# A change to a kernel

A Trainium2 kernel in raw Bass. Each change is traced through the code before it is run; then its result is given, and at the end why.

## The inputs

From the reference program:

~~~python
D_MODEL = 1024
BATCH = 1
SEQ = 512
DEPTH = 1
DEC_BATCH = 8
DEC_SEQ = 8
PAST_LEN = 256
PAGE_SIZE = 128
D_A = 512
CONV_W = 31
N_HEADS = 8
N_KV = 2
GROUP = N_HEADS // N_KV
HEAD_DIM = 64
D_ATT = N_HEADS * HEAD_DIM
N_IDX_HEADS = 4
D_IDX = 64
TOPK_MAX = 256
N_BUCKETS = 32
MAX_DIST = 128
Q_BLOCK = 128
D_C = 512
N_CGROUPS = 8
CHUNK = 128
N_EXPERTS = 16
N_GROUPS = 4
EXPERTS_PER_GROUP = N_EXPERTS // N_GROUPS
TOP_K_EXPERTS = 2
D_EXPERT = 512
ALPHA = (2 * DEPTH) ** 0.25
BETA = (8 * DEPTH) ** -0.25
LN_EPS = 1e-5
SPLIT_SIZES = [2 * D_A, D_ATT, N_KV * HEAD_DIM, N_KV * HEAD_DIM, N_IDX_HEADS * D_IDX, D_IDX, N_IDX_HEADS, 2 * D_C, 3 * D_MODEL]
SPLIT_OFFSETS = [int(o) for o in np.cumsum(SPLIT_SIZES)[:-1]]
D_IN = int(sum(SPLIT_SIZES))
kernel_name = "hybrid_conv_dsa_gmlp_moe_step"
~~~

The reference program's inputs, by name, type and shape:

~~~text
x_prompt: float32 [1, 512, 1024]
x_sample: float32 [8, 8, 1024]
cache_k: float32 [1, 20, 128, 2, 64]
cache_v: float32 [1, 20, 128, 2, 64]
cache_kidx: float32 [1, 20, 128, 64]
state_conv: float32 [1, 8, 30, 512]
page_table: int32 [8, 2]
c_prompt: float32 [1, 1024]
c_sample: float32 [8, 1024]
w_ada: float32 [1, 1024, 6144]
b_ada: float32 [1, 6144]
w_in: float32 [1, 1024, 6212]
b_in: float32 [1, 6212]
conv_k: float32 [1, 31, 512]
conv_b: float32 [1, 512]
lnA_g: float32 [1, 512]
lnA_b: float32 [1, 512]
lnC_g: float32 [1, 512]
lnC_b: float32 [1, 512]
w_s: float32 [1, 8, 128, 128]
b_s: float32 [1, 8, 128]
w_pa: float32 [1, 512, 1024]
w_pb: float32 [1, 512, 1024]
w_pc: float32 [1, 512, 1024]
w_o: float32 [1, 1024, 1024]
ln1_g: float32 [1, 1024]
ln1_b: float32 [1, 1024]
ln2_g: float32 [1, 1024]
ln2_b: float32 [1, 1024]
rel_table: float32 [32, 8]
w_router: float32 [1024, 16]
router_bias: float32 [16]
w_e_gate: float32 [1, 16, 1024, 512]
w_e_up: float32 [1, 16, 1024, 512]
w_e_down: float32 [1, 16, 512, 1024]
~~~

## The kernel

This version passes the check below. Parts that the changes do not touch are left out, as marked.

~~~python
import math
from contextlib import ExitStack
import numpy as np
import concourse.bass as bass
from concourse import mybir
F32 = mybir.dt.float32
I32 = mybir.dt.int32
ALU = mybir.AluOpType
ACT = mybir.ActivationFunctionType
AX = mybir.AxisListType
P = 128
D = 1024
KT = D // P
SEQ, NB, ST = 512, 8, 8
NS = NB * ST
NTOK = SEQ + NS
NT = 5
# ... lines 18 to 20 left out
DA, CW = 512, 31
# ... lines 22 to 25 left out
NE, NG, DE = 16, 4, 512
TOPK_P, TOPK_S = 128, 66
ALPHA = 2.0 ** 0.25
EPS = 1e-5
SLEN = 640
TABLE_END = 511
NEG, REPL, SELD = -1e30, -3e38, -2e38
# ... lines 33 to 38 stand in the diff
FIRST = [sum(NB_AT[:i]) for i in range(NE + 1)]
NBLK = FIRST[NE]
MIN_CAP = BLK * min(BLOCKS_OF)
MORE = -(-(NTOK - MIN_CAP) // TS)
TILES = -(-NBLK * BLK // TS)
NOV = 10
NHI = TILES + NOV
FAR_ROWS = TILES * TS
SLOTS = NHI * TS
FAR = 65536.0
C_A, C_AG, C_Q, C_K, C_V, C_QI, C_KI, C_WI, C_U, C_VV, C_G = 0, 512, 1024, 1536, 1664, 1792, 2048, 2112, 2116, 2628, 3140
# ... lines 50 to 56 stand in the diff
SLOT = 4096
GATED_AT = SLOT + SLOT // 2
A_CON = 0
A_RING = K_N
A_MG = A_RING + 3 * SLOT
A_HT = A_MG + 8 * NTOK
# ... lines 63 to 84 left out
A_SM = A_GT + 4 * HALF + 70
# ... lines 86 to 103 left out
A_QM = A_KTS + NB * PAST
A_VP = A_QM + 2 * (NB * P + P)
# ... lines 106 to 112 stand in the diff
A_H2 = A_R + 2 * D
A_H2T = A_H2 + 2 * D
A_RO = A_H2T + D
assert A_VP + 16 * P <= A_QK and A_HOT + 4 * P + 60 <= A_AE and A_RO + 1119 + R_ALL <= A_SM and SLEN <= NT * 512
A_G = A_BC
A_HG = A_G + 2 * D
A_DOWN3 = A_XR
A_HE = A_XR
A_HET = A_HE + 2 * DE
# ... lines 122 to 134 stand in the diff
        plan += [("acc", 2 * g, 0, 6), ("adp", g + 1), ("acc", 2 * g + 1, 0, 3), ("mT", g + 1), ("mod", g + 1), ("acc", 2 * g + 1, 3, 6)]
    plan += [("acc", 6, 0, 6)]
# ... lines 137 to 243 left out
class Steps:
    def __init__(self, eng, sem):
        self.eng, self.sem, self.n = eng, sem, 0
    def done(self, ins):
        ins.then_inc(self.sem, 1)
        self.n += 1
        return self.n
    def need(self, n=None):
        self.eng.wait_ge(self.sem, self.n if n is None else n)
    def link(self, ins):
        self.done(ins)
        self.need()
def build(nc, I, O, con_d, oh_d):
    tab_d = nc.dram_tensor("tables", [8, P, SLEN], F32).ap()
# ... lines 258 to 269 stand in the diff
        v = arena[:, at:at + n]
        if len(dims) == 2:
            v = v.rearrange("p (a b) -> p a b", b=dims[1])
        elif len(dims) == 3:
            v = v.rearrange("p (a b c) -> p a b c", b=dims[1], c=dims[2])
        elif len(dims) == 4:
            v = v.rearrange("p (a b c d) -> p a b c d", b=dims[1], c=dims[2], d=dims[3])
        return v
    con = V(A_CON, K_N)
    ident = con[:, K_ID:K_ID + P]
# ... lines 280 to 290 left out
    UN, VN = V(A_UN, NT, 512), V(A_VN, NT, 512)
    QT, KTT, QIT, KIT = V(A_QK, NC, NTOK), V(A_QK + 4 * NTOK, NTOK), V(A_QK + 5 * NTOK, 2, NTOK), V(A_QK + 7 * NTOK, NTOK)
    WS, BD, VA = V(A_WS, NCG, P), V(A_BD, NCG, NB, ST), V(A_VA, NT, P)
    PAR, PARH = V(A_PAR, NR), V(A_PAR + NR, NR)
# ... lines 295 to 297 left out
    BM, LP, PTT = V(A_BM, 2, 512), V(A_LP, 2, 512), V(A_PT, 2, 512)
    GT, PJ = V(A_GT, 2, HALF), V(A_GT + 2 * HALF, 2, HALF)
    sm = lambda o, n: arena[:, A_SM + o:A_SM + o + n]
    WI, MX8, STAT, MV, RSTD, NEGM, RSUM, RINV = sm(0, 20), sm(20, 8), sm(28, 12), sm(40, 2), sm(42, 1), sm(43, 2), sm(45, 2), sm(47, 2)
    VEPS, HALFN, BS2 = sm(49, 1), sm(50, 1), sm(51, 8)
# ... lines 303 to 318 left out
    X1, XR, R, H2, H2T = V(A_X1, NT, D), V(A_XR, 2, D), V(A_R, 2, D), V(A_H2, 2, D), V(A_H2T, KT, P)
# ... lines 320 to 322 left out
    SBUF_, SRES = V(r0 + 570, NT, 22), V(r0 + 680, NT, 22)
    RB, SUM5, SA, SB_, WGA, WGB = V(r0 + 790, 16), V(r0 + 806, 5), V(r0 + 811, 5), V(r0 + 816, 5), V(r0 + 821, 5), V(r0 + 826, 5)
# ... lines 325 to 349 stand in the diff
             "par": "T", "ck": "T", "ws": "T", "st": "T", "cT": "T", "mT": "T", "xT": "T", "xTs": "T", "kv": "T", "cvp": "T",
             "cvs": "T", "lnA1": "T", "lnA2": "T", "yc": "T", "pt": "T", "kit": "T", "kts": "T", "h2T": "T",
             "bd": "A", "oh": "A", "mix": "A", "dots": "A", "lg": "A", "pv": "A", "rt": "A", "cum": "A", "near": "A", "cnt": "A", "tk": None}
    ring_name = lambda key: "A" if key in EARLY[3:] else kinds[key[0]]
# ... lines 354 to 361 left out
    mm = Banks(banks[0:3], keys_of("M"), sem("mm_full"), [sem(f"mm_free{b}") for b in range(3)])
    tt = Banks(banks[3:5], keys_of("T"), sem("t_full"), [sem(f"t_free{b}") for b in range(2)])
    at = Banks(banks[5:8], keys_of("A"), sem("at_full"), [sem(f"at_free{b}") for b in range(3)])
# ... lines 365 to 375 left out
    whole_ring = arena[:, A_RING:A_RING + 3 * SLOT]
    wslot = lambda k: whole_ring[:, ring_at[k][0]:ring_at[k][0] + SLOT]
    def quarter_tiles(bank):
        return bank.rearrange("p (k n) -> p k n", n=P)
# ... lines 380 to 386 stand in the diff
    def each_further(eng, nov, one):
        with eng.If(nov > 0):
            with eng.Fori(0, NOV // 2) as i:
                for p in range(2):
                    with eng.If(nov > 2 * i + p):
                        one(2 * i + p, i, p)
    named = {}
    def ev(name):
        if name not in named:
            named[name] = sem(name)
        return named[name]
# ... lines 398 to 403 left out
    rows_of = lambda t: P if t < 4 else NS
# ... lines 405 to 505 left out
    def _(sp):
# ... lines 507 to 514 left out
        sp.dma_start(ints[0:1, I_PG:I_PG + 16], I["page_table"].rearrange("b g -> (b g)").unsqueeze(0)).then_inc(ev("page_ids"), 16)
# ... lines 516 to 522 left out
        def load_rows():
# ... lines 524 to 535 left out
            sp.dma_start(BC["lg"], I["ln1_g"].partition_broadcast(P)).then_inc(ev("rows_in"), 16)
            sp.dma_start(BC["lb"], I["ln1_b"].partition_broadcast(P)).then_inc(ev("rows_in"), 16)
        for _, what, n in sp_order:
            if what == "ring":
                if n < 2:
# ... lines 541 to 546 stand in the diff
                    sp.dma_start(W1[:, :, 128:132], w_in_cols(C_WI, C_WI + 4)).then_inc(ev("w132_in"), 16)
                load_weights(sp, n)
            elif what == "pages":
# ... lines 550 to 553 left out
                with sp.Fori(4 * n, 4 * n + 4) as g:
                    page = sp.value_load(ints[0:1, bass.ds(g, 1)], min_val=0, max_val=NPOOL - 1)
                    sp.dma_start(arena[:, bass.ds(g * P + A_KP, P)].rearrange("p (z d) -> p z d", z=2),
                                 I["cache_kidx"][0, bass.ds(page, 1)].rearrange("a s d -> (a s) d").unsqueeze(1).broadcast_to([P, 2, HD])).then_inc(ev("pages_in"), 16)
                    sp.dma_start(arena[:, bass.ds(g * P + A_VP, P)],
                                 I["cache_v"][0, bass.ds(page, 1)].rearrange("a s n d -> (a s) (n d)")).then_inc(ev("pages_in"), 16)
            elif what == "rows":
                load_rows()
            else:
                if n == 0:
                    sp.wait_ge(*tt.full(("kit", 3)))
                with sp.Fori(4 * n, 4 * n + 4) as g:
                    page = sp.value_load(ints[0:1, bass.ds(g, 1)], min_val=0, max_val=NPOOL - 1)
                    sp.dma_start(arena[:, bass.ds(g * P + A_KP, P)],
                                 I["cache_k"][0, bass.ds(page, 1)].rearrange("a s n d -> (a s) (n d)")).then_inc(ev("kpages_in"), 16)
        sp.wait_ge(ev("merged"), 48)
        sp.dma_start(WRT, I["w_router"].rearrange("(k p) e -> p k e", p=P)).then_inc(ev("router_in"), 16)
        sp.dma_start(RCON, con_d[:, K_N:K_ALL]).then_inc(ev("router_in"), 16)
        sp.dma_start(RB, I["router_bias"][0:1, :].partition_broadcast(P)).then_inc(ev("router_in"), 16)
# ... lines 573 to 584 left out
        sp.wait_ge(slot_out, rel[("wo", 1)])
        expert_weights(sp, 1, 3)
# ... lines 587 to 592 stand in the diff
            e = sp.value_load(ints[0:1, I_ORD + TURNS[i]:I_ORD + TURNS[i] + 1], min_val=0, max_val=NE - 1)
            z = 3 * (i % 2)
            sp.wait_ge(ev("hid_full"), FIRST[i - 1])
            if i == 9:
                sp.dma_start(BC2[:, 0, :], mod_d[0:1, 5 * D:6 * D].partition_broadcast(P)).then_inc(ev("rows2_in"), 16)
                sp.dma_start(BC2[0:NS, 1, :], bass.AP(mod_d.tensor, 6 * D + 5 * D, [[6 * D, NB], [0, ST], [1, D]])).then_inc(ev("rows2_in"), 16)
                sp.dma_start(BC2[:, 2, :], I["ln2_g"].partition_broadcast(P)).then_inc(ev("rows2_in"), 16)
                sp.dma_start(BC2[:, 3, :], I["ln2_b"].partition_broadcast(P)).then_inc(ev("rows2_in"), 16)
            expert_weights(sp, e, z)
            expert_weights(sp, e, z + 1)
            if i >= 3:
                sp.wait_ge(ev("dn_full"), FIRST[i - 2])
            else:
                sp.wait_ge(ev("weights_up"), 1)
            expert_down(sp, e, i % 3)
        sp.wait_ge(ev("further_known"), 1)
        nov = sp.value_load(ints[0:1, I_NOV:I_NOV + 1], min_val=0, max_val=NOV)
        def further_weights(s, i, p):
            e = sp.value_load(ints[0:1, bass.ds(s + I_E, 1)], min_val=0, max_val=NE - 1)
            sp.wait_ge(ev("hid_full"), s + (NBLK - 1))
            expert_weights(sp, e, 3 * p)
            expert_weights(sp, e, 3 * p + 1)
# ... lines 615 to 626 stand in the diff
        sp.wait_ge(ev("state_out"), 16)
        sp.wait_ge(ev("newv_out"), 16 * NT)
        sp.wait_ge(ev("vchunk_out"), 16)
    @block.gpsimd
    def _(pool):
        own = Steps(pool, ev("pool_own"))
        own.done(pool.memset(AE[:, :, 0:30], 0.0))
        own.done(pool.memset(HALFN, -0.5))
        def load_bada(n):
            if n >= 6:
                pool.wait_ge(ev("mod_row"), n - 5)
            pool.dma_start(bada_buf(n), I["b_ada"][:, 512 * n:512 * n + 512].partition_broadcast(9)).then_inc(ev(bada_in(n)[0]), 16)
# ... lines 639 to 641 left out
        def rstd(n, t=None):
            rstds[0] += 1
            pool.wait_ge(ev("var_ready"), rstds[0])
            pool.tensor_tensor(RSTD[0:n] if t is None else RSTDT[0:n, t:t + 1], VEPS[0:n], HALFN[0:n], ALU.pow).then_inc(ev("rstd_ready"), 1)
        for key in plan:
# ... lines 647 to 658 stand in the diff
                    for a, b, c in ((0, C_U, 1024), (1024, C_V, 128), (1152, C_WI, 4)):
                        pool.dma_start(BB[:, a:a + c], b_in[:, b:b + c].partition_broadcast(P)).then_inc(ev("biasb"), 16)
                    pool.dma_start(BB[:, 1156:1668], I["lnC_g"].partition_broadcast(P)).then_inc(ev("biasb"), 16)
                    pool.dma_start(BB[:, 1668:2180], I["lnC_b"].partition_broadcast(P)).then_inc(ev("biasb"), 16)
# ... lines 663 to 669 left out
            elif kind == "nat":
# ... lines 671 to 674 left out
                if what == "w":
# ... lines 676 to 678 left out
                    if t < 4:
                        dst = O["new_v_prompt"][0, 0, t * P:t * P + P].rearrange("s n d -> s (n d)")
                    else:
                        dst = O["new_v_sample"][0].rearrange("b s n d -> (b s) (n d)")
                    pool.dma_start(dst, VA[0:rows_of(t), t, :]).then_inc(ev("newv_out"), 16)
# ... lines 684 to 686 left out
                else:
# ... lines 688 to 691 left out
                    if t == 4:
                        pool.wait_ge(ev("v_full"), NT)
                        pool.dma_start(O["new_vchunk_sample"][0].rearrange("b t c -> (b t) c"), VN[0:NS, 4, :]).then_inc(ev("vchunk_out"), 16)
            elif kind == "lnA1":
                rstd(rows_of(key[1]))
            elif kind == "proj":
                _, x, f, h = key
                n = pair_no[(x, f, h)]
# ... lines 700 to 707 stand in the diff
                else:
                    own.link(pool.tensor_tensor(PJ[:, z, :], GT[:, z, :], PJ[:, z, :], ALU.mult))
# ... lines 710 to 726 left out
                    pool.wait_ge(ev("rows_in"), 16 * 9)
                rstd(n, t)
# ... lines 729 to 740 stand in the diff
            with pool.If(nov > s):
# ... lines 742 to 775 stand in the diff
        b_in = I["b_in"][0]
# ... lines 777 to 780 left out
        for n in range(NKV):
            act.dma_start(PRN[R_Q:R_Q + 4, n * HD:n * HD + HD],
                          b_in[C_Q + n * 256:C_Q + n * 256 + 256].rearrange("(c d) -> c d", d=HD)).then_inc(ev("small_in"), 16)
            act.dma_start(PRN[R_KI:R_KI + 1, n * HD:n * HD + HD], b_in[C_KI:C_KI + HD].unsqueeze(0)).then_inc(ev("small_in"), 16)
# ... lines 785 to 787 left out
        act.dma_start(PRN[NR:NR + 16, :], I["b_ada"][0, 0:2 * D].rearrange("(r n) -> r n", n=P)).then_inc(ev("small_in"), 16)
        act.dma_start(CKN[0:CW, :], I["conv_k"][0]).then_inc(ev("convk_in"), 16)
        def exps(u):
            i, c = units[u]
            if i != "s":
                k = P * (i + 1)
                for n in range(NKV):
                    act.wait_ge(ev("logits_up"), 2 * u + n + 1)
                    act.activation(LP[:, n, 0:k], LP[:, n, 0:k], ACT.Exp, bias=NEGM[:, n:n + 1], accum_out=RSUM[:, n:n + 1]).then_inc(ev("exp_done"), 1)
            else:
                act.wait_ge(ev("logits_up"), 32 + u - 15)
                act.activation(LP[:, 0, 0:320], LP[:, 0, 0:320], ACT.Exp, bias=NEGM[:, 0:1], accum_out=RSUM[:, 0:1]).then_inc(ev("exp_done"), 1)
        for key in plan:
# ... lines 801 to 845 left out
            elif kind == "fm" and key[1] != "a":
# ... lines 847 to 858 left out
                else:
                    dst, r = {"q": (QT[:, j], R_Q + j), "k": (KTT, R_K), "ki": (KIT, R_KI), "qi": (QIT[:, j % 2], R_QI + j)}[name]
# ... lines 861 to 878 left out
            elif kind in ("cvp", "cvs"):
                n, dst = (CW - 1, PTT[0:CW - 1, 0, :]) if kind == "cvp" else (NS, PTT[0:NS, 1, :])
# ... lines 881 to 890 left out
            elif kind == "nat":
# ... lines 892 to 898 left out
                else:
                    dst = UN if what == "u" else VN
# ... lines 901 to 906 left out
            elif kind == "lnA2":
# ... lines 908 to 910 left out
                for j in range(NJ):
                    if j == NJ - 1:
                        own.need()
                    last = act.activation(YT["A"][:, j, t * P:t * P + n], tt.tile(key)[:, j * P:j * P + n], ACT.Silu,
                                          bias=PAR[:, R_LB + j:R_LB + j + 1], scale=PAR[:, R_LG + j:R_LG + j + 1])
# ... lines 916 to 934 left out
            elif kind == "h2T":
# ... lines 936 to 941 left out
                act.activation(H2T[:, 4 * h:4 * h + 4, 0:n], src[:, :, 0:n], ACT.Copy).then_inc(tt.free(key), 1)
                if h == 1:
                    act.wait_ge(ev("r_known"), t + 1)
                    act.activation(X1[0:n, t, :], R[0:n, t % 2, :], ACT.Identity, bias=NMRT[0:n, t:t + 1], scale=RSTDT[0:n, t:t + 1]).then_inc(ev("x1_up"), 1)
            elif kind == "rt":
# ... lines 947 to 949 left out
                act.activation(TH[0:n, t, :], at.tile(key)[0:n, 0:NE], ACT.Tanh, scale=0.5).then_inc(at.free(key), 1)
        def rows_up(g, z):
            act.wait_ge(ev("gt_full"), g + 1)
            act.activation(HG[:, z, 0:4, :], quarter_tiles(banks[3]), ACT.Copy).then_inc(ev("gt_a"), 1)
        rows_up(0, 0)
        act.activation(HG[:, 0, 4:8, :], quarter_tiles(banks[4]), ACT.Copy).then_inc(ev("gt_b"), 1)
        for b in range(NBLK + 2):
            if b < NBLK:
                act.wait_ge(ev("hid_full"), b + 1)
                act.activation(HEB[:, b % 3, :], banks[b % 3][:, 0:P], ACT.Silu).then_inc(ev("he_silu"), 1)
            if b in tile_behind:
                g = tile_behind[b]
# ... lines 962 to 995 stand in the diff
        link, done, need = own.link, own.done, own.need
        ts, tt_, stt = dve.tensor_scalar, dve.tensor_tensor, dve.scalar_tensor_tensor
# ... lines 998 to 1001 left out
        def aggregate(n, width):
            stats_n[0] += 1
            link(dve.bn_aggr(MV[0:n], STAT[0:n, 0:width]))
            ts(VEPS[0:n], MV[0:n, 1:2], EPS, None, ALU.add).then_inc(ev("var_ready"), 1)
            dve.wait_ge(ev("var_ready"), stats_n[0])
            dve.wait_ge(ev("rstd_ready"), stats_n[0])
        def conv():
# ... lines 1009 to 1013 left out
            for j in range(NJ):
                ts(ACC[:, j, 0:SEQ], AES[:, j, 0:SEQ], CK[:, j, 0:1], PAR[:, R_CB + j:R_CB + j + 1], ALU.mult, ALU.add).then_inc(conv_n, 1)
            for j in range(NJ):
                ts(acc_s[j], old_s(j, 0), CK[:, j, 0:1], PAR[:, R_CB + j:R_CB + j + 1], ALU.mult, ALU.add).then_inc(conv_n, 1)
# ... lines 1018 to 1092 left out
        def place_tokens(ps):
# ... lines 1094 to 1105 left out
            dve.sem_inc(ev("order_known"), 1)
# ... lines 1107 to 1119 left out
            link(tt_(EQ, SLM, to_all(CAP), ALU.is_gt))
# ... lines 1121 to 1123 left out
            link(stt(EQ, SLM, -FAR, MSK, ALU.add, ALU.mult))
            link(dve.tensor_reduce(SA, EQ, AX.X, ALU.min))
# ... lines 1126 to 1141 stand in the diff
            link(dve.tensor_reduce(SUM5, GATE, AX.X, ALU.add))
            link(dve.reciprocal(SUM5, SUM5))
            link(tt_(GATE, GATE, SUM5.unsqueeze(2).broadcast_to([P, NT, NE]), ALU.mult))
            for s_, w_ in ((SA, WGA), (SB_, WGB)):
                link(tt_(EQ, SLM, s_.unsqueeze(2).broadcast_to([P, NT, NE]), ALU.is_equal))
# ... lines 1147 to 1149 left out
            tt_(OHW, OHW, WGAB.unsqueeze(2).broadcast_to([P, 2 * NT, NHI]), ALU.mult).then_inc(ev("rows_weighted"), 1)
        def further_tiles():
# ... lines 1152 to 1159 left out
            dve.sem_inc(ev("further_known"), 1)
        for key in plan:
# ... lines 1162 to 1218 left out
            elif kind == "fm" and key[1] == "a":
# ... lines 1220 to 1229 left out
                bias = PAR[:, R_A + j:R_A + j + 1]
# ... lines 1231 to 1377 left out
            elif kind == "wo":
# ... lines 1379 to 1405 left out
                if h == 1:
# ... lines 1407 to 1412 left out
                    for z in range(2):
                        c2 = slice(512 * z, 512 * z + 512)
                        stt(h2[:, c2], h2[:, c2], rs, BC["sh" + pick][0:n, c2], ALU.mult, ALU.add).then_inc(ev("h2_ready"), 1)
                    ts(NMRT[0:n, t:t + 1], mean, rs, -1.0, ALU.mult, ALU.mult).then_inc(ev("r_known"), 1)
# ... lines 1417 to 1419 left out
            elif kind == "near":
# ... lines 1421 to 1425 left out
                else:
                    link(tt_(NEAR, NEAR, ps[:, 0:1], ALU.add))
                    link(dve.tensor_copy(ints[:, I_L:I_L + 1], NEAR))
                    dve.sem_inc(ev("first_list"), 1)
                dve.sem_inc(at.free(key), 1)
            if kind == "rt":
                route(key[1])
# ... lines 1433 to 1447 stand in the diff
        def finish_x1(n):
            t = n // 2
            x1 = X1[0:rows_of(t), t, :]
            if n % 2 == 0:
                link(stt(x1, x1, ALPHA, BC["lg"][0:rows_of(t)], ALU.mult, ALU.mult))
            else:
                link(stt(x1, BC["lb"][0:rows_of(t)], ALPHA, x1, ALU.mult, ALU.add))
        for b in range(NBLK + 1):
# ... lines 1456 to 1460 left out
            if b < NBLK:
                dve.wait_ge(ev("he_silu"), b + 1)
                tt_(HEB[:, b % 3, :], HEB[:, b % 3, :], banks[b % 3][:, P:2 * P], ALU.mult).then_inc(ev("he_ready"), 1)
                if 6 <= b < 6 + 2 * NT:
                    if b == 6:
# ... lines 1466 to 1471 stand in the diff
            if b in tile_behind:
                g = tile_behind[b]
                rows_up(g, g % 2)
            if b >= 1:
                dve.wait_ge(ev("flip_full"), b)
                dve.tensor_copy(HETB[:, (b - 1) % 2], banks[5][:, 0:P].rearrange("p (c t) -> p c t", t=BLK)).then_inc(ev("het_up"), 1)
            if b == 2:
                spread_up()
        nov = dve.value_load(ints[0:1, I_NOV:I_NOV + 1], min_val=0, max_val=NOV)
        def further(s, i, p):
            rows_up(s + TILES, far_buf(p))
            dve.wait_ge(ev("he_silu"), s + (NBLK + 1))
            tt_(HE[:, p, :], HE[:, p, :], banks[1], ALU.mult).then_inc(ev("he_ready"), 1)
# ... lines 1485 to 1506 stand in the diff
            for k, (a, b) in enumerate(pairs_):
                last = pe.matmul(out, a, b, start=k == 0, stop=k == len(pairs_) - 1)
            return last
        def flip(out, src):
            return pe.transpose(out, src, ident[0:src.shape[0], 0:src.shape[0]])
# ... lines 1512 to 1541 left out
        for key in plan:
# ... lines 1543 to 1833 left out
            for lk in released:
                if last_use[lk] == pos[key]:
                    pe.wait_ge(ring_of.full_sem, ring_of.at[key] + 1)
                    pe.sem_inc(slot_out, 1)
        def row_list():
            pe.wait_ge(ev("slots_ready"), 1)
            pe.wait_ge(ev("gt_a"), 1)
            group(banks[3][:, 0:NHI], [(OHL[0:rows_of(t), NT * c + t, :], OHH[0:rows_of(t), NT * c + t, :]) for c in range(2) for t in range(NT)]).then_inc(ev("lst_full"), 1)
        def row_weights():
            pe.wait_ge(ev("rows_weighted"), 1)
            pe.wait_ge(ev("gt_b"), 1)
            group(banks[4][:, 0:NHI], [(OHL[0:rows_of(t), NT * c + t, :], OHW[0:rows_of(t), NT * c + t, :]) for c in range(2) for t in range(NT)]).then_inc(ev("wts_full"), 1)
# ... lines 1846 to 1855 stand in the diff
            if positive(g):
                pe.wait_ge(ev("gt_a"), g)
                pe.wait_ge(ev("gt_b"), g)
            for k in range(KT):
                last = pe.transpose(banks[3 + k // 4][:, (k % 4) * P:(k % 4) * P + P], G[:, z, k:D:KT], ident)
            last.then_inc(ev("gt_full"), 1)
        def hidden(b):
# ... lines 1863 to 1875 left out
            last.then_inc(ev("hid_full"), 1)
# ... lines 1877 to 1913 left out
        nov = pe.value_load(ints[0:1, I_NOV:I_NOV + 1], min_val=0, max_val=NOV)
        def further(s, i, p):
# ... lines 1916 to 1935 left out
            group(banks[7], [(HET[:, p, k, :], w[:, k, 512:D]) for k in range(NJ)]).then_inc(ev("dn_full"), 1)
# ... lines 1937 to 1944 left out
def constants():
# ... lines 1946 to 1953 left out
    c[0:ST, K_E8:K_E8 + P] = np.arange(ST)[:, None] == f % ST
    c[:, K_BLK:K_BLK + NB] = row // ST == np.arange(NB)[None, :]
    c[:, K_KEY:K_KEY + NE] = -np.arange(NE)[None, :] + 1e6 * np.maximum(2 - np.arange(NE), 0)
    c[:, K_NUM:K_NUM + NE] = np.arange(NE)
    c[:, K_BASE:K_BASE + NE] = [BLK * FIRST[TURNS.index(r)] - 1 for r in range(NE)]
# ... lines 1959 to 1964 stand in the diff
    c[:, K_N + R_LO:] = np.arange(TS) - TS
    return c
INPUTS = ["x_prompt", "x_sample", "cache_k", "cache_v", "cache_kidx", "state_conv", "page_table", "c_prompt", "c_sample",
          "w_ada", "b_ada", "w_in", "b_in", "conv_k", "conv_b", "lnA_g", "lnA_b", "lnC_g", "lnC_b", "w_s", "b_s",
          "w_pa", "w_pb", "w_pc", "w_o", "ln1_g", "ln1_b", "ln2_g", "ln2_b", "rel_table", "w_router", "router_bias",
# ... lines 1970 to 1975 left out
def kernel(**inputs):
# ... lines 1977 to 1979 left out
    arrays, I, O = {}, {}, {}
    for name in INPUTS:
# ... lines 1982 to 1985 left out
        I[name] = nc.dram_tensor("in_" + name, a.shape, mybir.dt.from_np(a.dtype), kind="ExternalInput").ap()
    for name, a in (("constants", constants()), ("buckets", buckets())):
        arrays[name] = a
        I[name] = nc.dram_tensor(name, a.shape, F32, kind="ExternalInput").ap()
    for name, shape in OUTPUTS:
        O[name] = nc.dram_tensor(name, shape, F32, kind="ExternalOutput").ap()
# ... lines 1992 to 1994 left out
~~~

## The check

Each version is built for the chip and then run in the instruction-level simulator with its race detector on. The run must end, and the outputs must be finite and agree with the reference within bounds. A version can fail by a data race, a semaphore race, a deadlock, NaN or inf, wrong values, a read of memory that it has not written, or a refusal by the build. The simulator fills memory that was never written with NaN and refuses most reads of bytes that still belong to an earlier tile.

## Change 1, to the kernel above

~~~diff
--- before.py
+++ after.py
@@ -33,6 +33,7 @@
 BIG = 1e30
 TS = 128
 BLK = 32
+YRS = 4
 TURNS = [0, 1, 2, 11, 3, 12, 4, 13, 5, 6, 7, 8, 14, 9, 10, 15]
 BLOCKS_OF = [3, 3, 5, 5, 4, 4, 3, 3, 3, 3, 3, 2, 2, 2, 2, 2]
 NB_AT = [BLOCKS_OF[r] for r in TURNS]
@@ -50,7 +51,7 @@
 D_IN = 6212
 NW = 132
 R_A, R_Q, R_K, R_QI, R_KI, R_G, R_CB, R_LG, R_LB, R_BS, NR = 0, 8, 12, 13, 15, 16, 40, 44, 48, 52, 60
-K_ID, K_PEN, K_TRI, K_ONE, K_PENS, K_E8, K_BLK, K_KEY, K_NUM, K_BASE, K_CAP, K_TOK, K_STEP, K_N = 0, 128, 256, 384, 512, 576, 704, 712, 728, 744, 760, 776, 784, 794
+K_ID, K_PEN, K_TRI, K_ONE, K_PENS, K_E8, K_BLK, K_KEY, K_NUM, K_BASE, K_CAP, K_TOK, K_STEP, K_DEST, K_LEFT, K_QTR, K_N = 0, 128, 256, 384, 512, 576, 704, 712, 728, 744, 760, 776, 784, 794, 804, 805, 806
 R_LT, R_THR, R_HI, R_LO = 0, NE * NE, NE * NE + MORE, NE * NE + MORE + NHI + 1
 R_ALL = R_LO + TS
 K_ALL = K_N + R_ALL
@@ -106,7 +107,7 @@
 A_RING2 = A_HT
 A_BC = A_AE
 A_X1 = A_BC + 8 * D
-assert 2 * NT * 23 + 732 <= D
+assert 2 * NT * 23 + 784 <= D
 A_HOT = A_RING2 + 3 * SLOT
 A_XR = A_X1 + NT * D
 A_R = A_XR + 2 * D
@@ -122,13 +123,14 @@
 A_Y = A_HET + 2 * DE
 assert A_Y + 2 * D <= A_DOWN3 + SLOT
 A_YR = A_MG
-A_HEB = A_YR + 2 * max(BLOCKS_OF) * 256
+A_HEB = A_YR + YRS * 256
 A_HETB = A_HEB + 3 * P
 assert A_HETB + 2 * P <= A_MG + 4 * D
 A_GA = A_RING2
 A_BC2 = A_HG + 2 * D
 assert A_BC2 + 4 * D <= A_X1
-A_O = A_H2
+A_O = A_RING
+assert NT * D <= 2 * SLOT
 def make_plan():
     plan = [("cT",), ("adp", 0), ("par",), ("mT", 0)] + [("xT", f) for f in range(KT)] + [("xTs",), ("mod", 0)]
     for g in range(3):
@@ -258,12 +260,12 @@
     row_d = nc.dram_tensor("table_rows", [8, SLEN], F32).ap()
     mod_d = nc.dram_tensor("mod", [9, 6 * D], F32).ap()
     h2_d = nc.dram_tensor("h2", [NTOK, D], F32).ap()
-    y_d = nc.dram_tensor("expert_rows", [SLOTS, D], F32).ap()
+    y_d = nc.dram_tensor("expert_rows", [2 * SLEN + P, D], F32).ap()
     with ExitStack() as ctx:
         build_in(nc, ctx, I, O, con_d, oh_d, row_d, tab_d, mod_d, h2_d, y_d)
 def build_in(nc, ctx, I, O, con_d, oh_d, row_d, tab_d, mod_d, h2_d, y_d):
     arena = ctx.enter_context(nc.sbuf_tensor("arena", [P, A_END], F32))
-    ints = ctx.enter_context(nc.sbuf_tensor("ints", [P, 96], I32))
+    ints = ctx.enter_context(nc.sbuf_tensor("ints", [P, 160], I32))
     sem = lambda name: ctx.enter_context(nc.semaphore(name))
     def V(at, *dims):
         n = int(np.prod(dims))
@@ -325,25 +327,25 @@
     SLM, EQ = V(r0 + 831, NT, NE), V(r0 + 911, NT, NE)
     WRT = V(r0 + 991, KT, NE)
     CNT, OVER, BEFORE, TEXP = sm(92, 16), sm(108, 16), sm(124, 16), sm(140, 16)
-    TOTAL, NMEAN, SQUARES, RSTD2 = sm(28, 5), sm(33, 5), sm(62, 5), sm(67, 5)
+    TOTAL, NMEAN, SQUARES, RSTD2, EPSN = sm(28, 5), sm(33, 5), sm(62, 5), sm(67, 5), sm(38, 1)
     RCON = V(r0 + 1119, R_ALL)
     OHL, GE, OHH = V(A_XR, 2 * NT, TS), V(A_XR + 2 * NT * TS, 2 * NT, NHI + 1), V(A_XR + 2 * NT * (TS + NHI + 1), 2 * NT, NHI)
     SAB, HIS = V(r0 + 811, 2 * NT), V(A_XR + 2 * NT * (TS + 2 * NHI + 1), 2 * NT)
     CMP, CMP2 = V(A_H2T, NE, NE), V(A_H2T + 256, NE, NE)
     KEY, NUM, BASE, CAP, ORD = (V(A_H2T + 512 + 16 * k, NE) for k in range(5))
-    ZERO = V(A_MG + 4 * D, 512)
-    WSL, WBLK, OHW = V(A_H2T + 640, NHI), V(A_H2T + 672, 4 * TILES), V(A_H2T + 732, 2 * NT, NHI)
+    WSD, WBLK, OHW = V(A_H2T + 640, 2, NHI), V(A_H2T + 692, 4 * TILES), V(A_H2T + 784, 2 * NT, NHI)
+    WSL, DST, LIST, LTMP, DBLK = WSD[:, 0, :], WSD[:, 1, :], V(A_H2T, NHI), V(A_H2T + 32, NHI), V(A_H2T + 64, 4 * TILES)
     WGAB = V(r0 + 821, 2 * NT)
     HOT, SUMM = V(A_HOT, 2, 2, P), V(A_HOT + 4 * P, 3, NE)
     AT01, OK01, NEAR = V(A_HOT + 4 * P + 48, 2), V(A_HOT + 4 * P + 50, 2), V(A_HOT + 4 * P + 52, 1)
     RSTDT, NMRT = sm(0, 5), sm(5, 5)
     GMK = sm(62, 20)
     GM8 = sm(84, 8)
-    I_PG, I_SA, I_SB, I_L, I_NOV, I_E, I_ORD = 0, 16, 21, 26, 52, 54, 64
+    I_PG, I_L, I_NOV, I_E, I_ORD, I_FAR, I_DEST = 0, 26, 52, 54, 64, 80, 90
     G, HG, HE, HET, YO = V(A_G, 2, D), V(A_HG, 2, KT, P), V(A_HE, 2, DE), V(A_HET, 2, 4, P), V(A_Y, 2, D)
-    YR, HEB, HETB = V(A_YR, 2, max(BLOCKS_OF), 256), V(A_HEB, 3, P), V(A_HETB, 2, 4, BLK)
+    YR, HEB, HETB = V(A_YR, YRS, 256), V(A_HEB, 3, P), V(A_HETB, 2, 4, BLK)
     gate_up = [arena[:, a:a + 2 * SLOT].rearrange("p (z k n) -> p z k n", z=2, k=KT) for a in (A_RING2, A_RING)]
-    GAT, BC2, OUT = V(A_GA, NT, D), V(A_BC2, 4, D), V(A_O, 2, D)
+    GAT, BC2, OUT = V(A_GA, NT, D), V(A_BC2, 4, D), V(A_O, NT, D)
     banks = [ctx.enter_context(nc.psum_tensor(f"bank{b}", [P, 512], F32))[:, :] for b in range(8)]
     plan = full_plan()
     kinds = {"mod": None, "acc": None, "adp": "T", "ada": "M", "fm": "M", "nat": "M", "gate": "M", "proj": "M", "wo": "M",
@@ -380,7 +382,9 @@
     def positive(x):
         return type(x) is not int or x > 0
     turn_of = [i for i in range(NE) for _ in range(NB_AT[i])]
-    STORED = [16 * sum(NB_AT[i % 2:i + 1:2]) for i in range(NE)]
+    stored = lambda d: (ev(f"yo_out{d % YRS}"), 16 * (d // YRS + 1))
+    far_stored = lambda i, p: (ev(f"yo_out{p}"), i * 16 + stored(max(d for d in range(NBLK) if d % YRS == p))[1])
+    stored_by = lambda n: [stored(max(d for d in range(n) if d % YRS == z)) for z in range(YRS)]
     tile_behind = {max(4 * g - 2, 3): g for g in range(1, TILES)}
     far_buf = lambda p: (p + TILES) % 2
     far_had = lambda p: (TILES + 1 - far_buf(p)) // 2
@@ -541,6 +545,7 @@
                     continue
                 if n == 3:
                     sp.wait_ge(ev("table_rows"), 16)
+                    sp.dma_start(O["y_prompt"][0, 0:3 * P, :], I["ln2_b"].partition_broadcast(3 * P)).then_inc(ev("y_based"), 16)
                     sp.dma_start(tab_d, row_d.unsqueeze(1).broadcast_to([8, P, SLEN])).then_inc(ev("table_out"), 16)
                     sp.dma_start(O["new_conv_sample"][0, :, 0:CW - 1 - ST, :], I["state_conv"][0, :, ST:CW - 1, :]).then_inc(ev("state_out"), 16)
                     sp.dma_start(W1[:, :, 0:128], w_in_cols(C_V, C_V + 128)).then_inc(ev("w132_in"), 16)
@@ -587,6 +592,7 @@
         expert_weights(sp, 1, 4)
         sp.wait_ge(ev("h2_ready"), 2 * NT)
         sp.dma_start(h2_d[SEQ:NTOK, :], H2[0:NS, 0, :]).then_inc(ev("h2_out0"), 16)
+        sp.wait_ge(ev("rows_gathered0"), 16)
         expert_down(sp, 1, 1)
         sp.wait_ge(ev("order_known"), 1)
         for i in range(2, NE):
@@ -615,12 +621,22 @@
             sp.wait_ge(ev("dn_full"), s + (NBLK - 1))
             expert_down(sp, e, 1 - p)
         each_further(sp, nov, further_weights)
+        sp.wait_ge(ev("hid_full"), FIRST[NE - 1])
+        for done_ in stored_by(FIRST[NE - 1]):
+            sp.wait_ge(*done_)
+        with sp.If(nov > 0):
+            for done_ in stored_by(NBLK):
+                sp.wait_ge(*done_)
+        for s in range(NOV):
+            with sp.If(nov > s):
+                sp.wait_ge(*far_stored(s // 2 + 1, s % 2))
         for t in range(NT):
-            sp.wait_ge(ev("out_ready"), t + 1)
+            sp.dma_start(GAT[0:rows_of(t), t, :], y_d[t * P:t * P + rows_of(t), :]).then_inc(ev(f"first_in{t}"), 16)
+        for t in (3, 4):
+            sp.wait_ge(ev("out_ready"), t - 2)
             dst = O["y_prompt"][0, t * P:t * P + P, :] if t < 4 else O["y_sample"].rearrange("b t f -> (b t) f")
-            sp.dma_start(dst, GAT[0:rows_of(t), t, :]).then_inc(ev(f"y_stored{t % 2}"), 16)
-        sp.wait_ge(ev("y_stored0"), 16 * 3)
-        sp.wait_ge(ev("y_stored1"), 16 * 2)
+            sp.dma_start(dst, OUT[0:rows_of(t), t, :]).then_inc(ev("y_stored"), 16)
+        sp.wait_ge(ev("y_stored"), 16 * NT)
         sp.wait_ge(ev("kv_out0"), 32 * 3)
         sp.wait_ge(ev("kv_out1"), 32 * 2)
         sp.wait_ge(ev("cv_out"), 16 * (1 + NB))
@@ -647,12 +663,6 @@
             kind = key[0]
             if kind == "ada":
                 n = key[1]
-                if n == 8:
-                    own.link(pool.memset(ZERO, 0.0))
-                    pool.dma_start(y_d[FAR_ROWS:SLOTS].rearrange("(p n) (h d) -> p (n h) d", p=P, d=512),
-                                   ZERO.unsqueeze(1).broadcast_to([P, NOV * TS * 2 // P, 512])).then_inc(ev("far_zeroed"), 16)
-                    pool.dma_start(y_d[NBLK * BLK:FAR_ROWS].rearrange("p (h d) -> p h d", d=512),
-                                   ZERO[0:FAR_ROWS - NBLK * BLK].unsqueeze(1).broadcast_to([FAR_ROWS - NBLK * BLK, 2, 512])).then_inc(ev("far_zeroed"), 16)
                 if n == 4:
                     pool.wait_ge(*tt.full(("adp", 3)))
                     b_in = I["b_in"]
@@ -700,8 +710,6 @@
                 z, cols = n % 2, slice(h * HALF, h * HALF + HALF)
                 pool.wait_ge(*mm.taken(("gate", x, f, h)))
                 own.link(pool.tensor_scalar(GT[:, z, :], GT[:, z, :], 1.0, None, ALU.add))
-                if (x, f, h) == ("A", KT - 1, 0):
-                    pool.wait_ge(ev("far_zeroed"), 32)
                 pool.wait_ge(*mm.taken(key))
                 if x == "A":
                     pool.tensor_tensor(MG[:, f, cols], GT[:, z, :], PJ[:, z, :], ALU.mult).then_inc(ev("merged"), 1)
@@ -729,12 +737,23 @@
         pool.wait_ge(ev("first_list"), 1)
         pool.wait_ge(ev("h2_out0"), 16 * 3)
         pool.wait_ge(ev("h2_out1"), 16 * 2)
-        for g in range(TILES):
+        def gather(g):
             if g == 1:
                 pool.wait_ge(ev("list_int"), 1)
             if g >= 2:
                 pool.wait_ge(ev("gt_full"), g - 1)
             pool.indirect_dma_start(G[:, g % 2, :], None, h2_d, bass.IndirectOffsetOnAxis(ints[:, I_L + g:I_L + g + 1], 0)).then_inc(ev(f"rows_gathered{g % 2}"), 16)
+        gather(0)
+        gather(1)
+        quarters = y_d.rearrange("r (c f) -> (r c) f", c=4)
+        for d in range(NBLK):
+            if d == 0:
+                pool.wait_ge(ev("weights_up"), 1)
+            for g in range(2, TILES):
+                if d == max(4 * g - 10, 1):
+                    gather(g)
+            pool.wait_ge(ev("yo_up"), d + 1)
+            pool.indirect_dma_start(quarters, bass.IndirectOffsetOnAxis(ints[:, I_DEST + d:I_DEST + d + 1], 0), YR[:, d % YRS, :], None).then_inc(stored(d)[0], 16)
         pool.wait_ge(ev("further_known"), 1)
         nov = pool.value_load(ints[0:1, I_NOV:I_NOV + 1], min_val=0, max_val=NOV)
         for s in range(NOV):
@@ -742,34 +761,25 @@
                 pool.wait_ge(ev("gt_full"), TILES + s - 1)
                 z, c = far_buf(s % 2), I_L + TILES + s
                 pool.indirect_dma_start(G[:, z, :], None, h2_d, bass.IndirectOffsetOnAxis(ints[:, c:c + 1], 0)).then_inc(ev(f"rows_gathered{z}"), 16)
-        pool.wait_ge(ev("yo_out0"), STORED[14])
-        pool.wait_ge(ev("yo_out1"), STORED[13])
-        with pool.If(nov > 0):
-            pool.wait_ge(ev("yo_out1"), STORED[15])
-        for s in range(NOV):
-            with pool.If(nov > s):
-                pool.wait_ge(ev(f"yo_out{s % 2}"), STORED[14 + s % 2] + 16 * (s // 2 + 1))
-        def first_rows(t):
-            n = rows_of(t)
-            pool.indirect_dma_start(GAT[0:n, t, :], None, y_d,
-                                    bass.IndirectOffsetOnAxis(ints[0:n, I_SA + t:I_SA + t + 1], 0)).then_inc(ev(f"first_in{t}"), 16)
-        def second_rows(t):
-            n = rows_of(t)
-            if t == 0:
-                pool.wait_ge(ev("yo_out1"), STORED[15])
-            pool.wait_ge(ev(f"first_in{t}"), 16)
-            pool.indirect_dma_start(GAT[0:n, t, :], None, y_d, bass.IndirectOffsetOnAxis(ints[0:n, I_SB + t:I_SB + t + 1], 0),
-                                    compute_op=ALU.add).then_inc(ev(f"pair_in{t}"), 16)
-        for t in range(NT + 2):
-            if t < NT:
-                first_rows(t)
-            if t >= 2:
-                second_rows(t - 2)
+                pool.wait_ge(ev("yo_up"), NBLK + s + 1)
+                c = I_FAR + s
+                pool.indirect_dma_start(y_d, bass.IndirectOffsetOnAxis(ints[:, c:c + 1], 0), YO[:, s % 2, :], None).then_inc(ev(f"yo_out{s % 2}"), 16)
+        for done_ in stored_by(NBLK):
+            pool.wait_ge(*done_)
         for t in range(NT):
             n = rows_of(t)
-            pool.wait_ge(ev("last_squares"), t + 1)
-            own.link(pool.tensor_scalar(RSTD2[0:n, t:t + 1], SQUARES[0:n, t:t + 1], 1.0 / D, EPS, ALU.mult, ALU.add))
-            pool.tensor_tensor(RSTD2[0:n, t:t + 1], RSTD2[0:n, t:t + 1], HALFN[0:n], ALU.pow).then_inc(ev("last_rstd"), 1)
+            pool.wait_ge(ev(f"first_in{t}"), 16)
+            pool.dma_start(GAT[0:n, t, :], y_d[SLEN + t * P:SLEN + t * P + n, :], accum_op=ALU.add).then_inc(ev(f"pair_in{t}"), 16)
+        for t in range(NT + 1):
+            if t < NT:
+                n = rows_of(t)
+                pool.wait_ge(ev("last_var"), t + 1)
+                pool.tensor_tensor(RSTD2[0:n, t:t + 1], SQUARES[0:n, t:t + 1], HALFN[0:n], ALU.pow).then_inc(ev("last_rstd"), 1)
+            if 1 <= t <= 3:
+                if t == 1:
+                    pool.wait_ge(ev("y_based"), 16)
+                pool.wait_ge(ev("scaled"), t)
+                pool.dma_start(O["y_prompt"][0, t * P - P:t * P, :], OUT[:, t - 1, :], accum_op=ALU.add).then_inc(ev("y_stored"), 16)
     @block.scalar
     def _(act):
         own = Steps(act, ev("act_own"))
@@ -962,34 +972,33 @@
                 rows_up(g, g % 2)
             d = b - 2
             if d >= 0:
-                i = turn_of[d]
                 act.wait_ge(ev("dn_full"), d + 1)
-                if i >= 2 and d == FIRST[i]:
-                    act.wait_ge(ev(f"yo_out{i % 2}"), STORED[i - 2])
+                if d >= YRS:
+                    act.wait_ge(*stored(d - YRS))
                 if d == 0:
                     act.wait_ge(ev("weights_up"), 1)
-                y = YR[:, i % 2, d - FIRST[i], :]
-                act.activation(y, banks[6 + d % 2][:, 0:256], ACT.Copy, scale=WBLK[:, d:d + 1]).then_inc(ev("yo_up"), 1)
-                act.wait_ge(ev("yo_up"), d + 1)
-                act.dma_start(bass.AP(y_d.tensor, d * BLK * D, [[256, 4], [D, BLK], [1, 256]]), y).then_inc(ev(f"yo_out{i % 2}"), 16)
+                act.activation(YR[:, d % YRS, :], banks[6 + d % 2][:, 0:256], ACT.Copy, scale=WBLK[:, d:d + 1]).then_inc(ev("yo_up"), 1)
         nov = act.value_load(ints[0:1, I_NOV:I_NOV + 1], min_val=0, max_val=NOV)
         def further(s, i, p):
             rows_up(s + TILES, far_buf(p))
             act.wait_ge(ev("hid_full"), s + (NBLK + 1))
             act.activation(HE[:, p, :], banks[0], ACT.Silu).then_inc(ev("he_silu"), 1)
-            act.wait_ge(ev("far_zeroed"), 32)
             act.wait_ge(ev("dn_full"), s + (NBLK + 1))
-            act.wait_ge(ev(f"yo_out{p}"), 16 * i + STORED[14 + p])
+            act.wait_ge(*far_stored(i, p))
             w = WSL[:, bass.ds(s + TILES, 1)]
             own.done(act.activation(YO[:, p, 0:512], banks[6], ACT.Copy, scale=w))
             act.activation(YO[:, p, 512:D], banks[7], ACT.Copy, scale=w).then_inc(ev("yo_up"), 1)
-            act.wait_ge(ev("yo_up"), s + (NBLK + 1))
-            act.dma_start(y_d[bass.ds(s * TS + FAR_ROWS, TS), :], YO[:, p, :]).then_inc(ev(f"yo_out{p}"), 16)
         each_further(act, nov, further)
         for t in range(NT):
             n = rows_of(t)
             act.wait_ge(ev("row_mean"), t + 1)
-            act.activation(G[0:n, t % 2, :], GAT[0:n, t, :], ACT.Square, bias=NMEAN[0:n, t:t + 1], accum_out=SQUARES[0:n, t:t + 1]).then_inc(ev("last_squares"), 1)
+            own.link(act.activation(G[0:n, t % 2, :], GAT[0:n, t, :], ACT.Square, bias=NMEAN[0:n, t:t + 1], scale=1.0 / 32, accum_out=SQUARES[0:n, t:t + 1]))
+            act.activation(SQUARES[0:n, t:t + 1], SQUARES[0:n, t:t + 1], ACT.Identity, bias=EPSN[0:n]).then_inc(ev("last_var"), 1)
+            if 1 <= t <= 3:
+                z = OUT[:, t - 1, :]
+                act.wait_ge(ev("last_rstd"), t)
+                act.wait_ge(ev("less_mean"), t)
+                act.activation(z, z, ACT.Copy, scale=RSTD2[:, t - 1:t]).then_inc(ev("scaled"), 1)
     @block.vector
     def _(dve):
         own = Steps(dve, ev("dve_own"))
@@ -1126,16 +1135,12 @@
             link(ts(SA, SA, FAR, None, ALU.add))
             link(tt_(SLM, SLM, MSK, ALU.mult))
             link(dve.tensor_reduce(SB_, SLM, AX.X, ALU.max))
-            done(dve.tensor_copy(ints[:, I_SA:I_SA + NT], SA))
-            link(dve.tensor_copy(ints[:, I_SB:I_SB + NT], SB_))
             link(tt_(GE, SAB.unsqueeze(2).broadcast_to([P, 2 * NT, NHI + 1]), RCON[:, R_HI:R_LO].unsqueeze(1).broadcast_to([P, 2 * NT, NHI + 1]), ALU.is_ge))
             link(dve.tensor_reduce(HIS, GE, AX.X, ALU.add))
             link(stt(HIS, HIS, -float(TS), SAB, ALU.mult, ALU.add))
             done(tt_(OHH, GE[:, :, 0:NHI], GE[:, :, 1:NHI + 1], ALU.subtract))
             link(tt_(OHL, HIS.unsqueeze(2).broadcast_to([P, 2 * NT, TS]), RCON[:, R_LO:].unsqueeze(1).broadcast_to([P, 2 * NT, TS]), ALU.is_equal))
-            tokens = con[:, K_TOK:K_TOK + NT].unsqueeze(2).broadcast_to([P, NT, NHI])
-            done(tt_(OHH[:, 0:NT], OHH[:, 0:NT], tokens, ALU.mult))
-            link(tt_(OHH[:, NT:2 * NT], OHH[:, NT:2 * NT], tokens, ALU.mult))
+            link(tt_(OHH, OHH, con[:, K_DEST:K_DEST + 2 * NT].unsqueeze(2).broadcast_to([P, 2 * NT, NHI]), ALU.mult))
             dve.sem_inc(ev("slots_ready"), 1)
         def weigh_rows():
             link(tt_(GATE, TH, MSK, ALU.mult))
@@ -1433,15 +1438,26 @@
         place_tokens(at.tile(("cnt",)))
         def list_up():
             dve.wait_ge(ev("lst_full"), 1)
-            link(dve.tensor_copy(ints[:, I_L + 1:I_L + NHI], banks[3][:, 1:NHI]))
+            link(dve.tensor_copy(LIST, banks[3][:, 0:NHI]))
+            link(ts(LTMP, LIST, SLEN + 0.5, -float(SLEN), ALU.is_gt, ALU.mult))
+            link(stt(LTMP, LIST, -1.0, LTMP, ALU.add, ALU.add))
+            link(ts(LTMP, LTMP, 0.0, None, ALU.max))
+            link(dve.tensor_copy(ints[:, I_L + 1:I_L + NHI], LTMP[:, 1:NHI]))
             dve.sem_inc(ev("list_int"), 1)
+            link(ts(LTMP, LIST, 0.0, con[:, K_LEFT:K_LEFT + 1], ALU.is_equal, ALU.mult))
+            link(stt(DST, LIST, -1.0, LTMP, ALU.add, ALU.add))
+            link(dve.tensor_copy(ints[:, I_FAR:I_FAR + NOV], DST[:, TILES:NHI]))
+            dve.sem_inc(ev("places_known"), 1)
             further_tiles()
         def weights_up():
             dve.wait_ge(ev("wts_full"), 1)
             dve.tensor_copy(WSL, banks[4][:, 0:NHI]).then_inc(ev("rows_weights"), 1)
         def spread_up():
             dve.wait_ge(ev("spread_full"), 1)
-            dve.tensor_copy(WBLK.rearrange("p (g q) -> p q g", q=4), banks[3][:, 64:64 + 4 * TILES].rearrange("p (q g) -> p q g", q=4)).then_inc(ev("weights_up"), 1)
+            both = banks[3][:, 64:64 + 8 * TILES].rearrange("p (q z g) -> p z q g", q=4, z=2)
+            done(dve.tensor_copy(WBLK.rearrange("p (g q) -> p q g", q=4), both[:, 0]))
+            link(ts(DBLK.rearrange("p (g q) -> p q g", q=4), both[:, 1], 4.0, con[:, K_QTR:K_QTR + 1], ALU.mult, ALU.add))
+            dve.tensor_copy(ints[:, I_DEST:I_DEST + 4 * TILES], DBLK).then_inc(ev("weights_up"), 1)
         def rows_up(g, z):
             dve.wait_ge(ev("gt_full"), g + 1)
             dve.tensor_copy(HG[:, z, 4:8, :], quarter_tiles(banks[4])).then_inc(ev("gt_b"), 1)
@@ -1466,6 +1482,7 @@
                         dve.wait_ge(ev("x1_up"), NT)
                     finish_x1(b - 6)
                 if b == NBLK - 6:
+                    done(dve.memset(EPSN, EPS))
                     dve.wait_ge(ev("rows2_in"), 64)
                     done(ts(BC2[:, 0, :], BC2[:, 0, :], 1.0, None, ALU.add))
                     link(ts(BC2[0:NS, 1, :], BC2[0:NS, 1, :], 1.0, None, ALU.add))
@@ -1485,22 +1502,20 @@
             dve.wait_ge(ev("flip_full"), s + (NBLK + 1))
             dve.tensor_copy(HET[:, p, :, :], quarter_tiles(banks[5])).then_inc(ev("het_up"), 1)
         each_further(dve, nov, further)
-        for t in range(NT + 1):
-            if t < NT:
-                n, a, m = rows_of(t), GAT[0:rows_of(t), t, :], NMEAN[0:rows_of(t), t:t + 1]
-                dve.wait_ge(ev(f"pair_in{t}"), 16)
-                link(tt_(a, a, BC2[0:n, 0 if t < 4 else 1, :], ALU.mult))
-                link(dve.tensor_tensor_reduce(out=a, in0=a, in1=X1[0:n, t, :], scale=1.0, scalar=0.0, op0=ALU.add, op1=ALU.add,
-                                              accum_out=TOTAL[0:n, t:t + 1]))
-                ts(m, TOTAL[0:n, t:t + 1], -1.0 / D, None, ALU.mult).then_inc(ev("row_mean"), 1)
-                dve.wait_ge(ev("row_mean"), t + 1)
-                done(stt(OUT[0:n, t % 2, :], a, m, BC2[0:n, 2, :], ALU.add, ALU.mult))
-            if t >= 1:
-                d = t - 1
-                n = rows_of(d)
-                need(own.n - (1 if t < NT else 0))
-                dve.wait_ge(ev("last_rstd"), d + 1)
-                stt(GAT[0:n, d, :], OUT[0:n, d % 2, :], RSTD2[0:n, d:d + 1], BC2[0:n, 3, :], ALU.mult, ALU.add).then_inc(ev("out_ready"), 1)
+        for t in range(NT):
+            n, a, m = rows_of(t), GAT[0:rows_of(t), t, :], TOTAL[0:rows_of(t), t:t + 1]
+            dve.wait_ge(ev(f"pair_in{t}"), 16)
+            link(tt_(a, a, BC2[0:n, 0 if t < 4 else 1, :], ALU.mult))
+            link(dve.tensor_tensor_reduce(out=a, in0=a, in1=X1[0:n, t, :], scale=1.0, scalar=0.0, op0=ALU.add, op1=ALU.add, accum_out=m))
+            ts(NMEAN[0:n, t:t + 1], m, -1.0 / (32 * D), None, ALU.mult).then_inc(ev("row_mean"), 1)
+            link(ts(m, m, -1.0 / D, None, ALU.mult))
+            stt(OUT[0:n, t, :], a, m, BC2[0:n, 2, :], ALU.add, ALU.mult).then_inc(ev("less_mean"), 1)
+        for t in (3, 4):
+            n = rows_of(t)
+            dve.wait_ge(ev("less_mean"), t + 1)
+            dve.wait_ge(ev("last_rstd"), t + 1)
+            z = OUT[0:n, t, :]
+            stt(z, z, RSTD2[0:n, t:t + 1], BC2[0:n, 3, :], ALU.mult, ALU.add).then_inc(ev("out_ready"), 1)
     @block.tensor
     def _(pe):
         def group(out, pairs_):
@@ -1846,10 +1861,11 @@
         def spread():
             pe.wait_ge(ev("rows_weights"), 1)
             pe.wait_ge(ev("list_int"), 1)
+            pe.wait_ge(ev("places_known"), 1)
             for q in range(4):
                 for c in range(4):
-                    last = pe.matmul(banks[3][BLK * c:BLK * c + BLK, 64 + q * TILES:64 + q * TILES + TILES], ident[:, q * BLK:q * BLK + BLK], WSL[:, 0:TILES],
-                                     start=True, stop=True)
+                    out = banks[3][BLK * c:BLK * c + BLK, 64 + 2 * q * TILES:64 + 2 * (q + 1) * TILES].rearrange("p (z g) -> p z g", z=2)
+                    last = pe.matmul(out, ident[:, q * BLK:q * BLK + BLK], WSD[:, :, 0:TILES], start=True, stop=True)
             last.then_inc(ev("spread_full"), 1)
         def gathered(g, z, had):
             pe.wait_ge(ev(f"rows_gathered{z}"), had)
@@ -1959,6 +1975,9 @@
     c[:, K_CAP:K_CAP + NE] = [BLK * n for n in BLOCKS_OF]
     c[:, K_TOK:K_TOK + NT] = p + P * np.arange(NT)[None, :]
     c[:, K_STEP:K_STEP + NOV] = np.arange(NOV)[None, :]
+    c[:, K_DEST:K_DEST + 2 * NT] = p + P * np.arange(2 * NT)[None, :] + 1
+    c[:, K_LEFT:K_LEFT + 1] = p + 2 * SLEN + 1
+    c[:, K_QTR:K_QTR + 1] = p // BLK
     c[:, K_N + R_LT:K_N + R_THR] = (np.arange(NE)[:, None] > np.arange(NE)[None, :]).reshape(1, -1)
     c[:, K_N + R_THR:K_N + R_HI] = TS * np.arange(MORE)
     c[:, K_N + R_HI:K_N + R_LO] = TS * np.arange(NHI + 1)
~~~

### Trace

1. Hunks in order.
- Constants: `YRS`, `K_DEST`, `K_LEFT`, `K_QTR`; `K_N` goes from 794 to 806.
- Layout: `A_HEB` moves, `A_O` becomes `A_RING`, `y_d` becomes [1408, 1024], `ints` grows to 160 columns, `WSD`/`DST`/`LIST`/`LTMP`/`DBLK`/`EPSN` are new, `OUT` has NT tiles.
- `stored`, `far_stored`, `stored_by` use `yo_out0..3`.
- SP: a base write of `ln2_b` into `y_prompt`, a wait on `rows_gathered0`, plain loads of GAT, two output stores.
- Pool: zeroing is removed; scatters join the gathers; plain accumulating DMAs and the tail follow.
- ACT: a four-slot YR ring and a new variance tail.
- DVE: destinations computed, spread, new tail.
- PE: `spread` moves two planes. The host constants follow.

2. Sizes. `BLOCKS_OF` sums to 49, so NBLK=49, TILES=13, NHI=23. WSD takes 640..686, WBLK 692..744, OHW 784..1014, inside D=1024. LIST 0..23, LTMP 32..55 and DBLK 64..116 fit below KEY at 512 but lie on CMP. DVE alone is shown filling both, and the LIST chain is linked before `further_tiles()`. In `ints`: I_L ends at 49, I_E 54..64, I_ORD 64..80, I_FAR 80..90, I_DEST 90..142. All fit. YR ends at A_MG+1024, HEB at 1408, HETB at 1664. The arena grows by 48 bytes per partition.

3. List values. `K_DEST` gives token+1 for first choices and 640+token+1 for second ones, in the SA-then-SB order of OHH. Token 575 second gives 1216. `LTMP` is -640 above 640.5, so the gather index is 575. An empty slot has LIST 0, gather index max(-1,0)=0, destination -1+(p+1281)=1280+p. The last is row 1407 of 1408. Column 0 of the gather list still comes from NEAR, while DST column 0 comes from the matmul, which covers all of `0:NHI`.

4. Spread. For q=3 the output spans columns 142..168 of bank 3. Moving and output shapes are both [2,13]; WSL is written before `rows_weights`, DST before `places_known`, and `spread` waits for both. Output partition 32c+m holds slot 32q+m. `DBLK` is 4·dest+c, and YR partition 32c+m holds quarter c of slot m; `quarters` uses row 4r+c. Largest index 4·1407+3=5631 of 5632. The final copy into `ints` carries `weights_up`, after `link` covered WBLK. Each `start=True` clears bits in its quadrants, not data, so planes written earlier in the bank survive, as the Trainium skill's PSUM page states.

5. Does the YR ring hold? d=0 to 3 need no old slot. d=4 makes ACT wait `yo_out0>=16`, which only DMA 0 can supply; DMA 4 needs `yo_up>=5`. d=48 waits `stored(44)`=192 on `yo_out0`. No two block DMAs on one semaphore overlap, so the skill's warning about two DMAs in flight sharing a semaphore is answered.

6. Do concurrent scatters hit one DRAM row? Real destinations are unique. Blocks d..d+3 use different 32-slot quarters, so their leftover rows differ; d and d+4 share leftover rows, but ACT waits for `stored(d)` before `yo_up` for d+4. Within one DMA all indices are distinct. This closes for blocks because YRS is not above 4.
Further tiles: s=0 waits for `yo_out0`>=208, and s=0 and s=1 share 1280+p with different semaphores. Rows are shared there only if `nov>0` and both sides have empty slots there. The drawn routing decides it: 1152 choices against 1568 places ranked by demand make overflow possible but not indicated.

7. Pool queue against the pipeline: can it deadlock? gather(2) is at d=1, gather(3) at d=2, gather(4) at d=6, gather(12) at d=38. gather(4) follows `yo_up>=6`, made by ACT at b=7, and needs `gt_full>=3`, already required by ACT's `rows_up(2)` at b=6. Tile 4 is not needed by ACT until b=14. gather(2) follows `yo_up>=1` at b=2, well before b=6; gather(12) needs `gt_full>=11`, met by `rows_up(10)` at b=38, while it follows `yo_up>=38` at b=39. `weights_up` at d=0 comes from DVE b=2, which needs `he_silu` 3, incremented by ACT before its d=0 wait. No cycle. In further tiles gather s+1 now follows `yo_up` of s; whether PE asks for the next tile earlier lies in left-out lines, reached only with overflow.

8. SP's new wait on `rows_gathered0>=16`: gather(0) needs `h2_out0` 48, and the third of those is issued just before this wait. Expert 1's down load comes after; the gather needs no down weights. It closes.

9. Early GAT loads. FIRST[15]=47, so SP waits 192, 192, 192, 176 on the four semaphores and `hid_full>=47`. Blocks 47 and 48 may still be writing. Do they touch rows 0..575? SA is the smaller slot of two different experts, so with nov=0 the last turn holds only second choices, rows 640 and up, or leftovers. With overflow `If(nov > 0)` adds all blocks and the far waits. GAT lies on `gate_up[0]`, last used by turn 14; turn 15 uses `gate_up[1]`. Would a detector see the scatter as whole-tensor? The earlier kernel's gathers from `y_d` ran beside stores of the last turn under the same detector, which suggests actual rows, though scatter treatment is not shown. This stays a residual risk.

10. Second rows. Pool waits `stored_by(NBLK)`: 208, 192, 192, 192, then `first_in{t}`, behind SP's far waits. The add is a DMA issued from GpSimd, the engine the DMA page demands for accumulation. Reads reach 640+575. OUT lies on `gate_up[1]`, 5120 of 8192 floats; DVE writes it after `pair_in0`, hence after every block's output.

11. Variance. NMEAN is -sum/(32·1024), scale is 1/32, so the accumulated squares are the variance itself. EPSN at column 38 is clear of NMEAN 33..37; its memset at b=43 precedes later links and `row_mean`. ACT links the accumulator before adding EPS. Pool takes the power after `last_var`.
In DVE `ts(NMEAN, m)` is followed at once by an in-place rewrite of m. That is write-after-read on one engine with no wait between; the skill's stale-value warning concerns read-after-write, not this. The read of new m sits behind `link`.

12. Tail handshakes. Trip t=1: ACT gives `last_var` 2, waits `last_rstd` 1 (pool trip 0) and `less_mean` 1, gives `scaled` 1; pool trip 1 waits `last_var` 2, then `scaled` 1. Trip 3 ends with `scaled` 3. DVE waits for nothing from ACT in its first loop. Tiles 3 and 4 wait `last_rstd` 4 and 5; `out_ready` 1 and 2 match `t - 2`.
Tiles 0..2: `y_based` 16 precedes the accumulation onto `ln2_b`, and rows 0..383 equal the three tiles. `y_stored` gets three increments from pool and two from SP; its only wait is the full 80. The base is added exactly once.

13. Removed zeroing: unused and empty slots are not read back, since only the two destination rows of each token are loaded. The `far_zeroed` waits in the hunks go with it.

14. Weighing. Nothing is certain to fail. The riskiest access is SP's GAT load beside scatters 47 and 48, closed by `stored_by(FIRST[NE - 1])` with SA as the minimum slot. Next is the leftover-row overlap of further tiles, possible only with overflow. The forecast is a pass.

Verdict before the run: it passes the check (chance of passing: 77 in 100).

### Result

The version deadlocked.

~~~text
DeadlockException: Deadlock detected!
simulate(): machine quiescent with 12 timeline(s) still parked — deadlock:
  Core 0: ACT waits for an instruction of its own.
  The program has branches, so an instruction said to be still to come may never run.
  Core 0: ACT is stuck at I-2838 (Activation, kernel.py:996): act_own (Sem209) is 47 and must be >= 49. ACT I-2840 (Activation, kernel.py:995) would add 1, but comes 1 instruction after this wait, on the same engine; 3 more instructions would add to it.
  Core 0: PE is stuck at I-11162 (EventSemaphore): barrier_Pool_Activation_PE_DVE_SP_release (Sem97) is 0 and must be >= 1. PL I-11169 (EventSemaphore) would add 4, but comes 12 instructions after I-1768, where PL is stuck.
  Core 0: SP is stuck at I-904 (DMACopy, kernel.py:638): out_ready (Sem176) is 0 and must be >= 1. DVE I-5126 (TensorScalarPtr, kernel.py:1518) would add 1, but DVE is stuck at it; 1 more instruction would add to it.
  Core 0: DVE is stuck at I-5126 (TensorScalarPtr, ker
~~~

## Why change 1 failed

Another version passed the same check. Against the failing version:

~~~diff
--- before.py
+++ after.py
@@ -636,7 +636,8 @@
             sp.wait_ge(ev("out_ready"), t - 2)
             dst = O["y_prompt"][0, t * P:t * P + P, :] if t < 4 else O["y_sample"].rearrange("b t f -> (b t) f")
             sp.dma_start(dst, OUT[0:rows_of(t), t, :]).then_inc(ev("y_stored"), 16)
-        sp.wait_ge(ev("y_stored"), 16 * NT)
+        sp.wait_ge(ev("y_added"), 16 * 3)
+        sp.wait_ge(ev("y_stored"), 16 * 2)
         sp.wait_ge(ev("kv_out0"), 32 * 3)
         sp.wait_ge(ev("kv_out1"), 32 * 2)
         sp.wait_ge(ev("cv_out"), 16 * (1 + NB))
@@ -779,7 +780,7 @@
                 if t == 1:
                     pool.wait_ge(ev("y_based"), 16)
                 pool.wait_ge(ev("scaled"), t)
-                pool.dma_start(O["y_prompt"][0, t * P - P:t * P, :], OUT[:, t - 1, :], accum_op=ALU.add).then_inc(ev("y_stored"), 16)
+                pool.dma_start(O["y_prompt"][0, t * P - P:t * P, :], OUT[:, t - 1, :], accum_op=ALU.add).then_inc(ev("y_added"), 16)
     @block.scalar
     def _(act):
         own = Steps(act, ev("act_own"))
@@ -992,7 +993,8 @@
         for t in range(NT):
             n = rows_of(t)
             act.wait_ge(ev("row_mean"), t + 1)
-            own.link(act.activation(G[0:n, t % 2, :], GAT[0:n, t, :], ACT.Square, bias=NMEAN[0:n, t:t + 1], scale=1.0 / 32, accum_out=SQUARES[0:n, t:t + 1]))
+            act.activation(G[0:n, t % 2, :], GAT[0:n, t, :], ACT.Square, bias=NMEAN[0:n, t:t + 1], scale=1.0 / 32, accum_out=SQUARES[0:n, t:t + 1]).then_inc(ev("last_squares"), 1)
+            act.wait_ge(ev("last_squares"), t + 1)
             act.activation(SQUARES[0:n, t:t + 1], SQUARES[0:n, t:t + 1], ACT.Identity, bias=EPSN[0:n]).then_inc(ev("last_var"), 1)
             if 1 <= t <= 3:
                 z = OUT[:, t - 1, :]
~~~

The rule comes from the code. `Steps.done` raises `self.n` once when the line is traced, while the semaphore rises only when the instruction runs.

In ACT's `further`, `own.done(act.activation(YO[:, p, 0:512], ...))` is traced twice (`p` = 0 and 1) inside `If(nov > 0)`. The new tail `own.link(act.activation(G..., ACT.Square, ...))` then waits for the absolute Python count.

The message fits exactly. There were 46 counted steps before `further`. Tracing it makes 48 and the link 49. This draw has `nov` = 0, so the body never runs and the Square raises `act_own` only to 47. ACT stops at t=0, and `last_var`, `last_rstd` and `out_ready` never follow.

`own.done` also stands in the passing kernel. What protected it there is that ACT's printed tail had no `own` wait after the body: its Square raised `last_squares`.

The repair's `.then_inc(ev("last_squares"), 1)` and `act.wait_ge(ev("last_squares"), t + 1)` count only unconditional instructions, which cures the fault. The `y_added` split plays no part in this stop. Whether it is needed is not run.

A chip would hang as well, since the semaphore wait cannot be met. With `nov` above 2 the wait could pass early instead (not run), and the Trainium skill warns that a ScalarE accumulator output can then be read stale.

The trace in hindsight. Step 11 went wrong with "ACT links the accumulator before adding EPS". It assumed that the wait number equals the number of increments executed. Step 12 then traced the tail handshakes without the `act_own` wait, so its "ACT gives `last_var` 2" is never reached.

The printed code had all of it: `self.n += 1` in `Steps.done`, `own.done(...)` in ACT's `further`, `for p in range(2)` under `eng.If(nov > 0)`, and a link placed after `each_further(act, nov, further)`. The static count gains 2 while the runtime count gains `nov`, which is 0 in the case that step 9 itself considered. Step 14's "Nothing is certain to fail" was therefore false: with `nov` 0 or 1 the wait for 49 cannot be met.

The block-phase counts in steps 5, 7, 9 and 10 stand. Step 6's leftover-row overlap in further tiles is also in the passing version. It is dormant on this draw and not run.

To carry over. When a change adds a wait on a Python-counted semaphore after a runtime `If` or loop, count the increments traced inside that body against those that run, starting with zero trips.
